# A change to a kernel

A Trainium2 kernel in raw Bass. Each change is traced through the code before it is run; then its result is given, and at the end why.

## The inputs

From the reference program:

~~~python
D_MODEL = 1024
BATCH = 1
SEQ = 512
DEPTH = 1
GRID_W = 64
CTX_LEN = 256
D_MIX = D_MODEL
RET_DIM = 64
RET_WIDTH = D_MIX // 2
RET_HEADS = RET_WIDTH // RET_DIM
RWKV_DIM = 64
RWKV_WIDTH = D_MIX - RET_WIDTH
RWKV_HEADS = RWKV_WIDTH // RWKV_DIM
DECAY_LORA = 64
ICLR_LORA = 64
GATE_LORA = 128
CHUNK = 128
CONV_W = 3
N_EXPERTS = 16
EC_CAPACITY = 2
D_EXPERT = D_MODEL
ROPE_BASE = 10000.0
NORM_EPS = 1e-6
RWKV_GN_EPS = 64e-5
RET_COLS = 5 * RET_WIDTH
RWKV_SPLITS = (RWKV_WIDTH, RWKV_WIDTH, RWKV_WIDTH, DECAY_LORA, DECAY_LORA, ICLR_LORA, GATE_LORA, GATE_LORA)
RWKV_COLS = sum(RWKV_SPLITS)
D_IN = RET_COLS + RWKV_COLS
DEPTH_2 = 2
N_MIXERS = 3
HEAD_DIM = 64
EPS = 1e-6
NEG_INF = -1e30
A_HEADS = D_MODEL // HEAD_DIM
A_WINDOWS = (128, 512, 2048)
A_DILATIONS = (1, 4, 16)
A_GROUPS = len(A_WINDOWS)
ROPE_THETA = 500000.0
ROPE_DIMS = HEAD_DIM // 4
B_CONV_WIDTH = 3
C_Q_HEADS = D_MODEL // HEAD_DIM
C_KV_HEADS = 4
C_THETA = 10000.0
Q_BLOCK = 128
D_FF = 4 * D_MODEL
def setup_inputs(seed=0):
    out = dict(first_inputs(seed))
    for name, value in second_inputs(seed + 1).items():
        if name != "x":
            out[name + "_2"] = value
    return out
def setup_inputs(seed=0):
    import zlib
    import numpy as np
    out = dict(_drawn_inputs(seed))
    spreads = {}
    factors = {'rwkv_lnx_b': 8.0,
     'norm1_2': 2.787,
     'a_q_gain_2': 8.0,
     'a_k_gain_2': 8.0,
     'norm2_2': 3.792}
    for name, (base, spread) in spreads.items():
        noise = np.random.default_rng([zlib.crc32(name.encode()), seed]).standard_normal(out[name].shape)
        drawn = base * np.exp(spread * noise) if base else spread * noise
        out[name] = __import__('jax').numpy.asarray(drawn.astype(out[name].dtype))
    for name, factor in factors.items():
        out[name] = (out[name] * factor).astype(out[name].dtype)
    return out
~~~

## The kernel

This version passes the check below. Parts that the changes do not touch are left out, as marked.

~~~python
from contextlib import ExitStack
import numpy as np
import concourse.bass as bass
from concourse import mybir
F32 = mybir.dt.float32
F32R = mybir.dt.float32r
U32 = mybir.dt.uint32
ALU = mybir.AluOpType
ACT = mybir.ActivationFunctionType
AX = mybir.AxisListType.X
P = 128
D = 1024
KD = D // P
T = 512
TC = 256
TA = T + TC
NT = T // P
NTC = TC // P
HD = 64
CH = 64
NBC = TC // CH
# ... lines 22 to 28 left out
E_N = 16
CAP = 2 * T // E_N
FF = 4 * D
GRID_W = 64
SLOTS = 5
PW = 256
# ... lines 35 to 41 left out
class Tally:
    def __init__(self, sem):
        self.sem, self.n = sem, 0
    def link(self, eng, ins):
        self.n += 1
        ins.then_inc(self.sem, 1)
        eng.wait_ge(self.sem, self.n)
    def mark(self, ins):
        self.n += 1
        ins.then_inc(self.sem, 1)
    def settle(self, eng):
        eng.wait_ge(self.sem, self.n)
# ... lines 54 to 57 left out
        self.panels, self.landed, self.shape, self.order, self.split = [], [], [], [], []
        self.slot, self.before = [], []
# ... lines 60 to 88 left out
    def add_matrix(self, w, rows, c0, c1, split=True, n_slot=SLOTS):
# ... lines 90 to 95 left out
    def view(self, buf, p, used=False):
# ... lines 97 to 153 left out
def consts():
# ... lines 155 to 177 left out
    turns = (t[:, None] * inv).astype(f).astype(np.float64)
# ... lines 179 to 188 left out
    own = gamma[2 * np.arange(4)[None] + (i // HD)[:, None]]
# ... lines 190 to 213 left out
def param_rows(a):
    rows = [[("c", 8, a["c"]), ("c_ctx", 8, a["c_ctx"]), ("b_mod", 48, a["b_mod"]), ("gains", 32, a["norm_gains"])],
# ... lines 216 to 235 left out
def front(nc, g, a, h_all, h_hi, h_lo):
# ... lines 237 to 257 left out
    step = Tally(sem("front_steps"))
    rows = param_rows(a)
    g.col = {}
    for n, group in enumerate(rows):
        at = 0
# ... lines 263 to 265 left out
    halves = (slice(0, 2), slice(64, 66))
    n_tile = NT + NTC
    with ExitStack() as tmp, nc.Block() as block:
        sb = lambda n, s: tmp.enter_context(nc.sbuf_tensor(n, s, F32))
# ... lines 270 to 277 left out
        part = [tmp.enter_context(nc.psum_tensor(f"mod_part{i}", [66, P], F32)) for i in range(2)]
# ... lines 279 to 300 left out
        def _(act):
            act.dma_start(g.ident[:], a["c_ident"]).then_inc(loaded[0], 16)
            act.wait_ge(padded, 1)
            for n, group in enumerate(rows):
                at = 0
                for name, k, src in group:
                    if name.endswith("_al"):
                        act.dma_start(raw[at:at + 1, n, 0:64], src.rearrange("(k n) -> k n", k=1)).then_inc(loaded[1], 16)
                    else:
                        act.dma_start(raw[at:at + k, n, :], src.rearrange("(k n) -> k n", n=P)).then_inc(loaded[min(n, 1)], 16)
# ... lines 311 to 325 left out
            for k in range(KD):
                act.wait_ge(lat_written, k + 1)
                nc.scalar.copy(h_hi[:, k, lat], h_all[:, k, lat]).then_inc(rounded, 1)
            for k in range(KD + 1):
# ... lines 330 to 333 left out
                if k:
                    act.wait_ge(ctx_written, k)
                    nc.scalar.copy(h_hi[:, k - 1, ctx], h_all[:, k - 1, ctx]).then_inc(rounded, 1)
        @block.tensor
        def _(pe):
            def turn(i):
# ... lines 340 to 349 left out
            pe.wait_ge(loaded[0], 16 * (1 + len(rows[0])))
            nc.tensor.transpose(params[:, 0, :], raw[:, 0, :], g.ident[:]).then_inc(params_turned, 1)
            pe.wait_ge(silu_ready, 1)
            for n in range(n_panel):
# ... lines 354 to 356 left out
                mod_panel(nc, g, part[n % 2], w, halves).then_inc(st.used, 1)
            pe.wait_ge(loaded[1], 16 * (1 + len(rows[1]) + len(rows[2])))
# ... lines 359 to 411 left out
class TokenNorm:
    def __init__(self, nc, g, tmp, name, x, banks, gain, permuted, out=None, shift=None, hi=None, lo=None, xn=None, junk=None):
        sb = lambda n, s: tmp.enter_context(nc.sbuf_tensor(name + n, s, F32))
        self.nc, self.g, self.x, self.banks, self.gain, self.shift = nc, g, x, banks, gain, shift
        self.out, self.hi, self.lo = out, hi, lo
        self.order = "c (j p) -> c j p" if permuted else "c (p j) -> c j p"
# ... lines 418 to 425 left out
        self.step = Tally(g.sem(name + "_steps"))
# ... lines 427 to 441 left out
    def scale(self, dve, j):
# ... lines 443 to 445 left out
        halves = self.x[:, j].rearrange("p (c t) -> p c t", c=2)
        self.nc.vector.tensor_scalar(self.xn[:, j], halves, c, None, ALU.mult).then_inc(self.scaled, 1)
    def turn(self, pe):
# ... lines 449 to 464 left out
    def lower(self, dve, k):
# ... lines 466 to 469 left out
        else:
            dve.wait_ge(self.rounded, k + 1)
            ins = self.nc.vector.scalar_tensor_tensor(self.lo[:, k], src, self.gain(k), self.hi[:, k].bitcast(F32), ALU.mult, ALU.subtract)
        ins.then_inc(self.written, 1)
class PostNorm:
    def __init__(self, nc, g, tmp, name, col, y, row, banks):
        sb = lambda n, s: tmp.enter_context(nc.sbuf_tensor(name + n, s, F32))
# ... lines 477 to 484 left out
        self.step = Tally(g.sem(name + "_steps"))
# ... lines 486 to 489 left out
    def spread_out(self, dve):
        self.nc.vector.tensor_tensor(self.diag[:], self.g.ident[:].unsqueeze(1).to_broadcast([P, KD, P]),
                                     self.col.unsqueeze(2).to_broadcast([P, KD, P]), ALU.mult).then_inc(self.diag_ready, 1)
    def rows(self, pe):
# ... lines 494 to 524 left out
    def add(self, dve, j, x, x_ready):
# ... lines 526 to 529 left out
        halves = x[:, j].rearrange("p (c t) -> p c t", c=2)
        self.nc.vector.scalar_tensor_tensor(halves, self.y[:, j], c, halves, ALU.mult, ALU.add).then_inc(x_ready, 1)
# ... lines 532 to 539 left out
    step = Tally(sem("ret_rope_steps"))
# ... lines 541 to 612 left out
def retention_states(nc, g, q_tok, k_tok, v_tok, qT, kT, S, fade, hop):
# ... lines 614 to 618 left out
    step = Tally(sem("ret_state_steps"))
    n_chunk = NTC + NT
    jobs = [(x, hp) for hp in range(4) for x in "qk"]
    with ExitStack() as tmp, nc.Block() as block:
# ... lines 623 to 626 left out
        def _(pe):
            def turn(n):
# ... lines 629 to 685 left out
def retention(nc, g, qT, kT, v_tok, gates, S, near, reach, latT):
# ... lines 687 to 697 left out
    step = Tally(sem("ret_norm_steps"))
    head = lambda e: slice(HD * e, HD * (e + 1))
# ... lines 700 to 815 left out
def conv(nc, dve, step, g, idx, out, parts, n=P):
# ... lines 817 to 828 left out
def rwkv_project(nc, g, hT, low, rkv, loads, prep_of):
# ... lines 830 to 832 left out
    step = Tally(sem("rw_conv_steps"))
# ... lines 834 to 839 left out
    with ExitStack() as tmp, nc.Block() as block:
        acc = [tmp.enter_context(nc.psum_tensor(f"rw_in{i}", [P, T], F32)) for i in range(6)]
        prep_banks = [tmp.enter_context(nc.psum_tensor(f"rw0_p{i}", [P, T], F32)) for i in range(2)]
        prep = prep_of([prep_banks] * 4)
# ... lines 844 to 945 left out
class RwkvPrep:
    def __init__(self, nc, g, hp, f, low, par, restart, temps, banks):
        nm = f"rw{hp}_"
        self.nc, self.g, self.hp, self.f, self.low, self.par, self.restart = nc, g, hp, f, low, par, restart
# ... lines 950 to 964 left out
        self.step = Tally(g.sem(nm + "prep_steps"))
# ... lines 966 to 1002 left out
        dst = (self.sg + (self.ic,))[i]
# ... lines 1004 to 1012 left out
    def exps(self, act, d):
# ... lines 1014 to 1019 left out
        self.nc.scalar.activation(f.pn[:, d, :].unsqueeze(2), b3[:, :, mid:mid + 1], ACT.Exp, scale=DECAY).then_inc(self.exps_out, 1)
# ... lines 1021 to 1036 left out
        V = self.nc.vector
# ... lines 1038 to 1040 left out
        V = self.nc.vector
# ... lines 1042 to 1046 left out
        V, sg, (e0, e1, e2) = self.nc.vector, self.sg[d], self.ex[d]
# ... lines 1048 to 1058 left out
        V, f = self.nc.vector, self.f
# ... lines 1060 to 1064 left out
        V = self.nc.vector
# ... lines 1066 to 1073 left out
        V, f, (e0, e1, e2) = self.nc.vector, self.f, self.ex[d]
# ... lines 1075 to 1079 left out
    def carries(self, dve, d):
        V, f = self.nc.vector, self.f
        NB = TA // CH
        dve.wait_ge(self.exps_out, 4 * d + 1)
        self.step.link(dve, V.tensor_tensor(f.pe[:, d], f.pc[:, d], f.pn[:, d], ALU.mult))
        for s0, s1, n0 in ((0, NB - 1, 1),) if d == 0 else ((1, NBC, 0), (NBC + 1, NB, NBC), (0, 1, NB - 1)):
# ... lines 1086 to 1088 left out
class RwkvOut:
    def __init__(self, nc, g, hp, f, low, par, latT, banks):
        nm = f"rwo{hp}_"
        self.nc, self.g, self.hp, self.f, self.low, self.par, self.latT, self.banks = nc, g, hp, f, low, par, latT, banks
# ... lines 1093 to 1102 left out
        self.step = Tally(g.sem(nm + "steps"))
# ... lines 1104 to 1140 left out
    def finish(self, dve, i):
        V, step, d = self.nc.vector, self.step, i // 3
# ... lines 1143 to 1150 left out
        if i % 3 == 0:
            dve.wait_ge(self.rooted, d + 1)
            ins = V.scalar_tensor_tensor(y, y, self.col("lnx_w"), self.sq[:, d], ALU.mult, ALU.mult)
        elif i % 3 == 1:
            ins = V.scalar_tensor_tensor(y, y, self.col("lnx_b"), self.f.bonus, ALU.add, ALU.add)
        else:
            dve.wait_ge(self.gated, d + 1)
            ins = V.tensor_tensor(y, y, self.banks[2][d][:], ALU.mult)
        step.mark(ins)
class ModPanels:
    def __init__(self, nc, g, hp, rows, part, banks):
        nm = f"rwm{hp}_"
        self.nc, self.g, self.hp, self.rows = nc, g, hp, rows
        self.n_panel = D // PW
        self.p0 = g.stream.taken
        self.kept = g.sem(nm + "rows_kept")
        self.turned = g.sem(nm + "turned")
        self.step = Tally(g.sem(nm + "steps"))
        self.halves = (slice(0, 2), slice(64, 66))
        self.part = part[0:98, 0:self.n_panel * HD].rearrange("r (n c) -> r n c", n=self.n_panel)
        self.turn = [b[:, 0:2 * self.n_panel].rearrange("p (n c) -> p n c", c=2) for b in banks]
    def rows_of(self, pe, lo, hi):
        for u in range(lo, hi):
            n, k = u // KD, u % KD
            if k == 0:
                self.w = self.g.stream.take(pe)
            for i in range(4):
                last = self.nc.tensor.matmul(self.part[32 * i:32 * i + 2, n], self.g.silu[:, k, :], self.w[:, k, i * HD:(i + 1) * HD],
                                             start=(k == 0), stop=(k == KD - 1))
            if k == KD - 1:
                last.then_inc(self.g.stream.used, 1)
    def keep(self, act):
        act.wait_ge(self.g.stream.used, self.p0 + self.n_panel)
        for i in range(4):
            last = self.nc.scalar.copy(self.rows[self.halves[i // 2], :, HD * (i % 2):HD * (i % 2 + 1)], self.part[32 * i:32 * i + 2])
        last.then_inc(self.kept, 1)
    def transpose(self, pe):
        pe.wait_ge(self.kept, 1)
        for i in range(2 * self.n_panel):
            h = self.halves[i % 2]
            last = self.nc.tensor.transpose(self.turn[i % 2][:, i // 2], self.rows[h, i // 2, :], self.g.ident[h, h])
        last.then_inc(self.turned, 1)
    def add(self, dve):
        V, g, hp, step = self.nc.vector, self.g, self.hp, self.step
        dve.wait_ge(self.turned, 1)
        c0 = (2 + hp) * KD
        for ins in mod_add(self.nc, g, c0, self.turn):
            step.mark(ins)
        step.settle(dve)
        gains = lambda i: g.cols[:, g.col["gains"] + i * KD:g.col["gains"] + (i + 1) * KD]
        if hp == 2:
            step.link(dve, V.tensor_scalar(g.ffn_scale[:], g.mod[:, c0:c0 + KD, :], 1.0, None, ALU.add))
            step.mark(V.tensor_tensor(g.ffn_scale[:], g.ffn_scale[:], gains(2).unsqueeze(2).to_broadcast([P, KD, 2]), ALU.mult))
        elif hp in (0, 3):
            step.mark(V.tensor_tensor(g.post[:, hp // 3], g.mod[:, c0:c0 + KD, 0], gains(1 + 2 * (hp // 3)), ALU.mult))
def rwkv_scan(nc, g, hp, f, tri, prep_of, out_of):
    sem = g.sem
    nm = f"rws{hp}_"
    NB, NL = TA // CH, T // CH
    LV = 5
    pe_done = [sem(nm + f"pe_jobs{d}") for d in range(2)]
    dve_done = [sem(nm + f"dve_jobs{d}") for d in range(2)]
    act_done = [sem(nm + f"act_jobs{d}") for d in range(2)]
    pool_done = [sem(nm + f"masks{d}") for d in range(2)]
    v_placed = sem(nm + "v_placed")
    v_turned = sem(nm + "v_turned")
    zeroed = sem(nm + "other_heads_zeroed")
    step = Tally(sem(nm + "steps"))
    order = [list(range(NB)), list(range(NBC - 1, -1, -1)) + list(range(NB - 1, NBC - 1, -1))]
# ... lines 1220 to 1227 stand in the diff
        RB = b_("RB", NL)
        Vt = tmp.enter_context(nc.sbuf_tensor(nm + "Vt", [P, NB, CH], F32))
        spare = g.weight_spare[:]
        at = 0
        def carve(slots):
            nonlocal at
            x = spare[:, at:at + slots * CH].rearrange("p (s t) -> p s t", t=CH)
            at += slots * CH
            return x
        both = [carve(2 * NB).rearrange("p (s h) t -> p s h t", h=2) for _ in range(2)]
        M, MT = ([both[d][:, :, i] for d in range(2)] for i in range(2))
        RK = [carve(NL) for _ in range(2)]
        Bt = b_("Bt")
        T1, ZV = AK, WV
# ... lines 1242 to 1267 stand in the diff
                yield 1, n + i
            for i in range(n):
                yield 1, i
                yield 0, n + i
        def four_tiles():
            for s in range(0, NB, 2):
                yield 0, s
                yield 1, s
                yield 0, s + 1
                yield 1, s + 1
        def two_tiles(first):
            for s in range(0, NB, 2):
                yield 0, s
                yield 1, s
            for s in range(1, NB, 2):
                yield first, s
                yield 1 - first, s
        @block.tensor
        def _(pe):
            mm = nc.tensor.matmul
            dve = lambda d, job: pe.wait_ge(dve_done[d], dve_jobs.index(job) + 1)
            act = lambda d, job: pe.wait_ge(act_done[d], act_jobs.index(job) + 1)
            def product(name, d, x, xs, y, ys, outs, cells):
                for h, s in cells:
                    last = mm(cell(d, name, *outs(h, s), NB // 2), at(x[d], *xs(h, s)), at(y[d], *ys(h, s)), start=True, stop=True)
                return last
            def turn(name, d, src):
                for h, s in both_heads(NB // 2):
                    last = mm(cell(d, name, h, s, NB // 2), src[head(h), chunk(s)], eye(h), start=True, stop=True)
                return last
            def bank_free(name, d):
# ... lines 1299 to 1302 left out
                if name == "V":
                    pe.wait_ge(v_turned, 1)
# ... lines 1305 to 1308 left out
            def run(name, d):
                bank_free(name, d)
                if name in ("SB", "SM"):
                    outs, cells = (left, two_tiles(1)) if name == "SB" else (right, four_tiles())
# ... lines 1313 to 1338 left out
                elif name == "AKV":
                    act(d, "BT")
                    pe.wait_ge(v_turned, 1)
                    for h, s in four_tiles():
                        last = mm(cell(d, name, *right(h, s), NB // 2), AK[d][head(h), s], Vt[head(h), s], start=True, stop=True)
                elif name[0] == "T":
                    lv = int(name[1])
                    pe.wait_ge(pool_done[d], lv)
                    if lv == 1:
                        act(d, "M0")
                    else:
                        dve(d, f"M{lv - 1}")
                    last = product(name, d, E[lv % 2], left, M, left, right, four_tiles())
                elif name[0] == "M":
                    lv = int(name[1])
                    act(d, name.replace("M", "T"))
                    if lv == 1:
                        act(d, "AKV")
                    else:
                        dve(d, f"N{lv - 1}")
                    last = product(name, d, MT, right, T1, right, left, four_tiles())
                elif name[0] == "N":
                    lv = int(name[1])
                    act(d, name.replace("N", "T"))
                    if lv > 1:
                        dve(d, f"N{lv - 1}")
                    last = product(name, d, T1, right, MT, right, right, two_tiles(0))
                elif name == "XA":
                    act(d, "AT")
                    dve(d, "N4")
                    last = product(name, d, MT, right, At, right, left, four_tiles())
                elif name == "XV":
                    dve(d, "N4")
                    last = product(name, d, MT, right, WV, right, left, four_tiles())
                elif name == "ZA":
                    pe.wait_ge(pool_done[d], LV)
# ... lines 1375 to 1387 stand in the diff
                    last = product(name, d, XA, left, Bt, own, own, both_heads(NB // 2))
                elif name == "H":
                    dve(d, "YV")
                    for h, s in both_heads(NB // 2):
                        dst = cell(d, name, h, s, NB // 2)
                        mm(dst, Bt[d][head(h), s], at(XV[d], *left(h, s)), start=True, stop=False)
                        last = mm(dst, Kt[d][head(h), s], Vt[head(h), s], start=False, stop=True)
                elif name == "RP":
                    dve(d, "G")
                    for h, s in both_heads(NL // 2):
                        last = mm(cell(d, name, h, s, NL // 2), at(XA[d], *left(h, NBC + s)), RB[d][head(h), s], start=True, stop=True)
                elif name[0] == "S":
                    n = int(name[1:])
                    dve(d, "H")
                    dve(d, f"S{n - 1}")
# ... lines 1403 to 1418 stand in the diff
            if prep:
                prep.decay(pe, 0)
            for d in range(2):
                run("SR", d)
                run("KT", d)
            bank_free("V", 0)
            for h, s in both_heads(NB // 2):
                last = mm(cell(0, "V", h, s, NB // 2), f.v[head(h), chunk(s)], eye(h), start=True, stop=True)
            last.then_inc(v_placed, 1)
            for job in pe_jobs[5:]:
                if prep and job == "BT":
                    prep.decay(pe, 1)
                elif prep and job == "AKV":
                    prep.gate(pe)
                elif prep and job == "T1":
                    prep.head_sums(pe)
# ... lines 1435 to 1462 stand in the diff
                out.load(sp)
            st.load_until(sp, p0 + mods.n_panel)
# ... lines 1465 to 1480 stand in the diff
                    a, b = order[d][0], order[d][1]
                    V.tensor_copy(S[d][:, b], H[d][:, a]).then_inc(dve_done[d], 1)
# ... lines 1483 to 1520 stand in the diff
                for d in range(2):
                    run(job, d)
                if prep and job == "SR":
                    prep.squares(dve)
                    prep.accumulate(dve, 0)
                    prep.keys(dve)
                    prep.bound(dve)
                elif prep and job == "N1":
                    dve.wait_ge(v_turned, 1)
                    prep.keep_bonus(dve)
                    prep.norm_keys(dve)
                elif prep and job == "N2":
                    dve.wait_ge(pe_done[0], pe_jobs.index("BT") + 1)
                    prep.scale_rows(dve, 0)
# ... lines 1535 to 1545 stand in the diff
                elif out and job in states[0:7]:
                    out.finish(dve, states.index(job))
            mods.add(dve)
        @block.scalar
        def _(act):
# ... lines 1551 to 1573 stand in the diff
                if prep and job == "M0":
                    prep.sigmoid(act, 1)
                elif prep and job == "BT":
                    prep.sigmoid(act, 2)
                elif prep and job == "T1":
                    prep.root(act)
                elif prep and job == "T2":
# ... lines 1581 to 1591 stand in the diff
                            zero = g.ident[head(1 - h), chunk(h)].unsqueeze(1).to_broadcast([HD, NB, CH])
                            nc.scalar.copy(GT[d][head(1 - h), :, h], zero).then_inc(zeroed, 1)
                    mods.keep(act)
        @block.gpsimd
        def _(pool):
            for lv in range(1, LV + 1):
                for d in range(2):
                    if lv == 1:
                        pool.wait_ge(dve_done[d], dve_jobs.index("SB") + 1)
                    if lv >= 3:
                        pool.wait_ge(pe_done[d], pe_jobs.index(f"T{lv - 2}") + 1)
                    nc.gpsimd.tensor_tensor(E[lv % 2][d][:], AT[d][:], tri[:, 2 + lv, d].unsqueeze(1).to_broadcast([P, NB, CH]),
                                            ALU.mult).then_inc(pool_done[d], 1)
                if prep and lv == 4:
                    pool.wait_ge(pe_done[0], pe_jobs.index("KT") + 1)
                    prep.scale_keys(pool, 0)
            if prep:
                pool.wait_ge(pe_done[0], pe_jobs.index("AT") + 1)
                prep.scale_normed(pool, 0)
                pool.wait_ge(pe_done[1], pe_jobs.index("AT") + 1)
                prep.scale_keys(pool, 1)
                prep.scale_normed(pool, 1)
def rwkv_out(nc, g, hp, f, low, par, latT):
    st = g.stream
    with ExitStack() as tmp, nc.Block() as block:
        acc = [tmp.enter_context(nc.psum_tensor(f"rwo{hp}_p{i}", [P, T], F32)) for i in range(6)]
# ... lines 1618 to 1641 left out
def project_rows(nc, g, name, part, x, norm_of, x_after=None, xn=None, junk=None, begun=None):
# ... lines 1643 to 1704 left out
def project_mixed(nc, g, name, xT, hi, lo, x, x_loads, loads, post_of, norm_of):
# ... lines 1706 to 1714 left out
    with ExitStack() as tmp, nc.Block() as block:
# ... lines 1716 to 1746 left out
        def _(act):
            st.round_until(act, p0 + 1)
            for k in range(KD):
                nc.scalar.copy(hi[:, k], xT[:, k]).then_inc(rounded, 1)
# ... lines 1751 to 1791 left out
def router(nc, g, h2T, w_r, pick, tokrow, tokcol, xsT, selT, h2, sel):
# ... lines 1793 to 1809 left out
    step = Tally(sem("router_steps"))
    rounds = CAP // 8
    with ExitStack() as tmp, nc.Block() as block:
        sb = lambda n, s, dt=F32: tmp.enter_context(nc.sbuf_tensor("router_" + n, s, dt))
# ... lines 1814 to 1816 left out
        rows = sb("logit_rows", [E_N, T])
# ... lines 1818 to 1821 left out
        bank = [tmp.enter_context(nc.psum_tensor(f"router_b{i}", [P, 512], F32)) for i in range(8)]
        logit, turn, both = bank[0], bank[1], bank[2:4]
# ... lines 1824 to 1874 left out
        def _(act):
            def round_tokens(i):
                act.wait_ge(tok_turned, i + 1)
                nc.scalar.copy(by_row(h2[0], i), from_turn(i)).then_inc(tok_rounded, 1)
# ... lines 1879 to 1884 left out
            for k in range(KD):
                act.wait_ge(gathered, k + 1)
                nc.scalar.copy(xsT[:, k, 0:512], bank[4 + k % 4][:]).then_inc(stored, 1)
        @block.vector
        def _(dve):
# ... lines 1890 to 1897 left out
            V.tensor_copy(rows[:], turn[0:E_N, :]).then_inc(logits_kept, 1)
# ... lines 1899 to 1934 left out
def expert_order():
    order = [("gate_up", e) for e in range(3)]
# ... lines 1937 to 1942 left out
def early_steps():
    steps = [[] for _ in expert_order()]
    at = expert_order().index
    for unit, n in ((("gate_up", 1), 0), (("gate_up", 2), 2), (("gate_up", 3), 4), (("down", 0), 6)):
# ... lines 1947 to 1950 left out
        for i, unit in enumerate(units):
            steps[at(unit)] += [(first, 2 * i), (first, 2 * i + 1)]
    return steps
def experts(nc, g, xsT, ye, selT, h2, sel):
# ... lines 1955 to 1957 left out
    order = expert_order()
# ... lines 1959 to 1968 left out
    with ExitStack() as tmp, nc.Block() as block:
# ... lines 1970 to 1973 left out
        turn = [tmp.enter_context(nc.psum_tensor(f"moe_t{i}", [P, 4, P], F32)) for i in range(2)]
# ... lines 1975 to 1986 left out
        def _(pe):
            last_turned = -1
            def early(t, i):
# ... lines 1990 to 1997 left out
                bank = turn[n % 2][:].rearrange("p k t -> p (k t)")
# ... lines 1999 to 2063 left out
        def _(act):
            for e in range(E_N):
# ... lines 2066 to 2068 left out
                for h in range(2):
                    by_row = gu[:, e % 2, :, h * 64:(h + 1) * 64].rearrange("t k p -> t p k")
                    nc.scalar.copy(by_row, acc[e % 2][h][:].rearrange("t (p k) -> t p k", k=KD)).then_inc(copied, 1)
                for i in range(2):
# ... lines 2073 to 2075 left out
                    nc.scalar.activation(silu[:, i], turn[i][:, :, 0:CAP], ACT.Silu).then_inc(silued, 1)
        @block.vector
        def _(dve):
            def hide(e):
                q = e // 2
                for i in range(2):
# ... lines 2082 to 2084 left out
                    nc.vector.tensor_tensor(hid[:, q % 2, e % 2, 4 * i:4 * i + 4, :], silu[:, i], turn[i][:, :, CAP:P], ALU.mult).then_inc(hidden, 1)
            def keep(t):
                for i, (first, n) in enumerate(steps[t]):
                    u = int(counts[t]) + i
                    bank = turn[n % 2][:].rearrange("p k t -> p (k t)")
                    dve.wait_ge(stepped, u + 1)
                    if first is None:
                        nc.vector.tensor_copy(xsT[:, n, 512:1024], bank).then_inc(step_kept, 1)
                        continue
                    part = xsT[:, n, 0:512]
                    if first == 0:
                        dve.wait_ge(st.used, gate_up_done(E_N // 2 - 1))
                        nc.vector.tensor_copy(part, bank).then_inc(step_kept, 1)
                    else:
                        dve.wait_ge(step_kept, u - 7)
                        nc.vector.tensor_tensor(part, part, bank, ALU.add).then_inc(step_kept, 1)
# ... lines 2101 to 2186 left out
def dilated(nc, g, f, groups, acc, spill, tables, restore, moves, num, md, o_tok, o_hi, o_lo):
# ... lines 2188 to 2211 left out
    step = Tally(sem("a_steps"))
# ... lines 2213 to 2221 left out
        n, hp, i, s = units[u]
        return range(2 * i, 2 * i + 2) if is_near(n) else range(NT)
    with ExitStack() as tmp, nc.Block() as block:
# ... lines 2225 to 2254 left out
        def _(pe):
            w = None
            tp_free, pv_free = None, None
            def project(m):
# ... lines 2259 to 2265 left out
                if m >= N_SLOT:
                    if j == 0:
                        pe.wait_ge(o_lowered, 4)
                    left = lambda a, i: (o_hi, o_lo)[a][0][:, i, j * P:(j + 1) * P]
# ... lines 2270 to 2317 left out
            def turn(u, e):
# ... lines 2319 to 2384 left out
        def _(act):
            def empty(m):
# ... lines 2387 to 2409 left out
                nc.scalar.copy((f.q, f.k, groups[n].v)[part % 3][:, j, :], flat(acc[j][:])).then_inc(emptied, 1)
# ... lines 2411 to 2413 left out
            def write_q(n, hp):
# ... lines 2415 to 2417 left out
                nc.scalar.copy(f.qT[:, hp, HALO:HALO + T], flat(tp[:])).then_inc(q_written, 1)
# ... lines 2419 to 2426 left out
            def copy(u, e):
                n = 2 * u + e
                act.wait_ge(turned, n + 1)
                if n >= 2:
                    act.wait_ge(applied, n - 1)
                nc.scalar.copy(f.pT[e][:], tp[:]).then_inc(copied, 1)
# ... lines 2433 to 2435 left out
            def round_out(half, c):
                act.wait_ge(o_turned, 4 * half + c + 1)
                nc.scalar.copy(o_hi[half][:, c], flat((sc[c % 2] if half else tp)[:])).then_inc(o_rounded, 1)
# ... lines 2439 to 2476 left out
        def _(dve):
# ... lines 2478 to 2509 left out
            def scale(i, h=slice(0, GH)):
# ... lines 2511 to 2521 left out
                if n_head == GH:
                    rows = x.rearrange("p j (h d) -> p (j h) d", d=HD)
# ... lines 2524 to 2669 left out
def mlp_order():
    NP, quarters = D // PW, FF // D
    order = [(1, 0, n) for n in range(NP)]
# ... lines 2673 to 2679 left out
def mlp(nc, g, nm, yT, x, norm_of=None, store=None):
    sem, st = g.sem, g.stream
    p0 = st.taken
    NP = D // PW
    order = mlp_order()
# ... lines 2685 to 2690 left out
    with ExitStack() as tmp, nc.Block() as block:
# ... lines 2692 to 2736 left out
        def _(act):
            st.round_until(act, p0 + 2)
            for t, (kind, q, n) in enumerate(order):
# ... lines 2740 to 2742 left out
                if kind == 1:
# ... lines 2744 to 2749 left out
                    nc.scalar.copy(hid_hi[:, q % 2, c], hid[:, q % 2, c]).then_inc(rounded, 1)
# ... lines 2751 to 2797 left out
def gated_conv(nc, g, yT, z_hi, z_lo):
# ... lines 2799 to 2803 left out
    step = Tally(sem("gc_steps"))
    n_chunk = D // PW
    with ExitStack() as tmp, nc.Block() as block:
# ... lines 2807 to 2831 left out
        def _(act):
            def split(c):
                act.wait_ge(emptied, c + 1)
                nc.scalar.copy(z_hi[:, 2 * c:2 * c + 2], z[:, c % 2]).then_inc(rounded, 1)
# ... lines 2836 to 2880 left out
def program(nc, a, out):
    with ExitStack() as ctx:
        g = Buffers()
        g.sb = lambda n, s, dt=F32: ctx.enter_context(nc.sbuf_tensor(n, s, dt))
        g.sb_in = lambda stack, n, s, dt=F32: stack.enter_context(nc.sbuf_tensor(n, s, dt))
# ... lines 2886 to 2895 left out
            return nc.alloc_sbuf_tensor_at(name, shape, dtype, offset=nc.sbuf_base - size if side == "left" else nc.sbuf_top)
# ... lines 2897 to 2925 left out
        for hp in range(4):
# ... lines 2927 to 2964 left out
        with ExitStack() as first:
            latT = g.sb_in(first, "latT", [P, KD, T])
            lat_lo = g.twin("latT_lo", [P, KD, T], F32R)
            with ExitStack() as mix:
# ... lines 2969 to 2973 left out
                with ExitStack() as ret:
# ... lines 2975 to 2978 left out
                    states = g.sb_in(ret, "ret_states", [P, 2, 4, NT, HD])
# ... lines 2980 to 2995 left out
                buf = lambda stack, n, shape: g.sb_in(stack, "rw_" + n, [P] + shape)
# ... lines 2997 to 2999 left out
                tri = buf(rw, "tri", [9, 2, CH])
# ... lines 3001 to 3006 left out
                R, Y, bonus = buf(rw, "R", [2, T]), buf(rw, "Y", [2, T]), buf(rw, "bonus", [T])
# ... lines 3008 to 3043 left out
            halves = lambda x: [x[:, 4 * i:4 * i + 4, :].rearrange("p k t -> p (k t)") for i in range(2)]
            st.slots[SLOTS:] = [g.weight_spare[:, i * KD * PW:(i + 1) * KD * PW] for i in range(2)] + halves(latT) + halves(lat_spare)
            by_token = lambda x: x.rearrange("(p j) d -> p j d", j=NT)
            with ExitStack() as moe:
# ... lines 3048 to 3078 left out
                quarters = xsT[:].rearrange("p (j c) t -> p j c t", c=2)
# ... lines 3080 to 3084 left out
            with ExitStack() as att:
# ... lines 3086 to 3113 left out
                for j, lo, hi, first in ((0, 0, HALO, T - HALO), (0, HALO, P, 0), (1, 0, P, HALO), (2, 0, P, HALO + P), (3, 0, P, HALO + 2 * P)):
                    rows = slice(first // NT, (first + hi - lo) // NT)
# ... lines 3116 to 3168 left out
~~~

## The check

Each version is built for the chip and then run in the instruction-level simulator with its race detector on. The run must end, and the outputs must be finite and agree with the reference within bounds. A version can fail by a data race, a semaphore race, a deadlock, NaN or inf, wrong values, a read of memory that it has not written, or a refusal by the build. The simulator fills memory that was never written with NaN and refuses most reads of bytes that still belong to an earlier tile.

## Change 1, to the kernel above

~~~diff
--- before.py
+++ after.py
@@ -1220,8 +1220,8 @@
     states = [f"S{n}" for n in range(1, NB - 1)]
     pe_jobs = ["SB", "SM", "SK", "SR", "KT", "M0", "BT", "AKV", "T1", "M1", "N1", "T2", "M2", "N2", "T3", "M3", "N3", "T4", "AT", "N4",
                "XA", "XV", "ZA", "ZV", "YA", "YV", "G", "H", "RP"] + states + ["Y"]
-    dve_jobs = ["SB", "SM", "SK", "SR", "M1", "N1", "M2", "N2", "M3", "N3", "N4", "YA", "YV", "G", "H", "RP"] + ["S0"] + states
-    act_jobs = ["KT", "M0", "BT", "AKV", "T1", "T2", "T3", "T4", "AT", "XA", "XV", "ZA", "ZV", "Y"]
+    dve_jobs = ["SB", "SM", "SK", "SR", "M1", "N1", "M2", "N2", "M3", "N3", "N4", "XV", "ZV", "YA", "YV", "G", "H", "RP"] + ["S0"] + states
+    act_jobs = ["KT", "M0", "BT", "AKV", "T1", "T2", "T3", "T4", "AT", "XA", "ZA", "Y"]
     with ExitStack() as tmp, nc.Block() as block:
         b_ = lambda n, s=NB: [tmp.enter_context(nc.sbuf_tensor(f"{nm}{n}{d}", [P, s, CH], F32)) for d in range(2)]
         AT, AK, E1, E0, WV, Kt = (b_(n) for n in ("AT", "AK", "E1", "E0", "WV", "Kt"))
@@ -1242,26 +1242,26 @@
         XA, XV = AT, E0
         At, GT, H, Rp, S = M, both, AK, WV, E1
         E = [E0, E1]
-        bank = [[tmp.enter_context(nc.psum_tensor(f"{nm}q{r}{b}", [P, T], F32)) for b in range(2)] for r in range(3)]
+        bank = [tmp.enter_context(nc.psum_tensor(f"{nm}q{r}", [P, 2, T], F32)) for r in range(3)]
         prep_banks = [tmp.enter_context(nc.psum_tensor(f"{nm}p{b}", [P, T], F32)) for b in range(2)]
         prep = prep_of([prep_banks] * 4) if prep_of else None
         out = out_of([prep_banks] * 3) if out_of else None
         st, p0 = g.stream, g.stream.taken
         turns = [("SB", 0), ("SB", 1), ("SM", 0), ("SM", 1), ("SK", 0), ("SK", 1), ("SR", 0), ("KT", 0), ("SR", 1), ("KT", 1), ("V", 0)]
-        turns += [(job, d) for job in pe_jobs[5:] for d in range(2)]
+        turns += [(job, d) for job in pe_jobs[5:-1] for d in range(2)]
         region = {turn: i % 3 for i, turn in enumerate(turns)}
-        mods = ModPanels(nc, g, hp, f.Y[0:66, 1].rearrange("r (n c) -> r n c", c=P), bank[region["S1", 1]][1], prep_banks)
+        mods = ModPanels(nc, g, hp, f.Y[0:66, 1].rearrange("r (n c) -> r n c", c=P), bank[region["S1", 1]][:, 1], prep_banks)
+        y_bank = [bank[region[turn]][:, 1] for turn in (("S1", 0), ("S2", 0))]
         head = lambda h: slice(HD * h, HD * (h + 1))
         chunk = lambda s: slice(CH * s, CH * (s + 1))
-        part = lambda d, name, b, n=NB // 2: bank[region[name, d]][b][:, 0:n * CH].rearrange("p (s t) -> p s t", t=CH)
-        cell = lambda d, name, h, i, n: bank[region[name, d]][i // n][head(h), (i % n) * CH:(i % n + 1) * CH]
+        part = lambda d, name, n=NB // 2: bank[region[name, d]][:, :, 0:n * CH].rearrange("p b (s t) -> p b s t", t=CH)
+        two_banks = lambda x: x.rearrange("p (b s) t -> p b s t", b=2)
+        cell = lambda d, name, h, i, n: bank[region[name, d]][head(h), i // n, (i % n) * CH:(i % n + 1) * CH]
         eye = lambda h: g.ident[head(h), head(h)]
         own = lambda h, s: (h, s)
         left = lambda h, s: (h, NB // 2 * (h ^ s & 1) + s // 2)
         right = lambda h, s: (h ^ s & 1, NB // 2 * h + s // 2)
         at = lambda x, row, s: x[head(row), s]
-        halves = [slice(0, NB // 2), slice(NB // 2, NB)]
-        half_lat = [slice(0, NL // 2), slice(NL // 2, NL)]
         def both_heads(n):
             for i in range(n):
                 yield 0, i
@@ -1375,13 +1375,13 @@
                     act(d, "XA")
                     last = product(name, d, E[LV % 2], left, XA, left, right, four_tiles())
                 elif name == "ZV":
-                    act(d, "XV")
+                    dve(d, "XV")
                     last = product(name, d, E[LV % 2], left, XV, left, right, four_tiles())
                 elif name == "YA":
                     act(d, "ZA")
                     last = product(name, d, MT, right, T1, right, left, four_tiles())
                 elif name == "YV":
-                    act(d, "ZV")
+                    dve(d, "ZV")
                     last = product(name, d, MT, right, ZV, right, left, four_tiles())
                 elif name == "G":
                     dve(d, "YA")
@@ -1403,16 +1403,23 @@
                     s = order[d][n]
                     if n == 1:
                         pe.wait_ge(zeroed, 2 + 2 * d)
-                    last = mm(bank[region[name, d]][0][:, 0:HD], GT[d][:, s].rearrange("p h t -> p (h t)"), S[d][:, s], start=True, stop=True)
-                elif name == "Y":
+                    last = mm(bank[region[name, d]][:, 0, 0:HD], GT[d][:, s].rearrange("p h t -> p (h t)"), S[d][:, s], start=True, stop=True)
+                last.then_inc(pe_done[d], 1)
+            def latent(d, h, s):
+                return y_bank[d][head(h), (s - NBC) * CH:(s - NBC + 1) * CH]
+            def outputs(n):
+                for d in range(2):
                     dve(d, "RP")
-                    dve(d, states[-1])
-                    for h, s in both_heads(NL // 2):
-                        dst = cell(d, name, h, s, NL // 2)
-                        mm(dst, at(XV[d], *left(h, NBC + s)), RB[d][head(h), s], start=True, stop=False)
-                        mm(dst, Vt[head(h), NBC + s], RK[d][head(h), s], start=False, stop=False)
-                        last = mm(dst, S[d][head(h), NBC + s], Rp[d][head(h), s], start=False, stop=True)
-                last.then_inc(pe_done[d], 1)
+                    dve(d, f"S{n - 1}")
+                quarters = [(h, d, order[d][n]) for h, d in ((0, 0), (1, 1), (1, 0), (0, 1))]
+                for h, d, s in quarters:
+                    mm(latent(d, h, s), at(XV[d], *left(h, s)), RB[d][head(h), s - NBC], start=True, stop=False)
+                for h, d, s in quarters:
+                    mm(latent(d, h, s), Vt[head(h), s], RK[d][head(h), s - NBC], start=False, stop=False)
+                last = {}
+                for h, d, s in quarters:
+                    last[d] = mm(latent(d, h, s), S[d][head(h), s], Rp[d][head(h), s - NBC], start=False, stop=True)
+                return last
             for job in pe_jobs[0:3]:
                 for d in range(2):
                     run(job, d)
@@ -1435,28 +1442,31 @@
                 elif prep and job == "T2":
                     prep.bonus_sums(pe)
                 if job == "Y":
-                    run(job, 0)
                     if out:
                         pe.wait_ge(out.step.sem, 7)
                     elif prep:
                         pe.wait_ge(prep.bonus_kept, 1)
+                    last = outputs(NB - 1)
+                    for d in range(2):
+                        last[d].then_inc(pe_done[d], 1)
                     mods.transpose(pe)
-                    run(job, 1)
                     continue
                 for d in range(2):
                     run(job, d)
                 if out and job == "AT":
                     out.sums(pe, prep.bonus_kept if prep else None)
-                elif out and job == "ZA":
+                elif out and job == "ZV":
                     out.square_sums(pe)
                 elif out and job == "YV":
                     out.gates(pe)
-                elif job in states[0:4]:
-                    n = states.index(job)
-                    mods.rows_of(pe, 4 * n, 4 * n + 4)
-                elif job in states[-4:]:
-                    n = states[-4:].index(job) + 4
-                    mods.rows_of(pe, 4 * n, 4 * n + 4)
+                elif job in states:
+                    n = int(job[1:])
+                    if n >= NBC:
+                        outputs(n)
+                    if n <= 4:
+                        mods.rows_of(pe, 4 * n - 4, 4 * n)
+                    elif n >= 7:
+                        mods.rows_of(pe, 4 * n - 12, 4 * n - 8)
         @block.sync
         def _(sp):
             if out:
@@ -1465,16 +1475,14 @@
         @block.vector
         def _(dve):
             V = nc.vector
-            mask = lambda i, d, n: tri[:, i, d].unsqueeze(1).to_broadcast([P, n, CH])
+            mask = lambda i, d, n=NB // 2: tri[:, i, d].unsqueeze(1).unsqueeze(1).to_broadcast([P, 2, n, CH])
+            unit = lambda rows: tri[rows, 8, 0].unsqueeze(1).unsqueeze(1).to_broadcast([rows.stop - rows.start, 2, NB // 2, CH])
             def run(name, d):
                 own = lambda job: dve.wait_ge(dve_done[d], dve_jobs.index(job) + 1)
                 if name == "SM":
                     dve.wait_ge(pe_done[d], pe_jobs.index(name) + 1)
-                    for b, c in enumerate(halves):
-                        step.mark(V.tensor_tensor(MT[d][:, c], part(d, name, b), mask(2, d, NB // 2), ALU.mult))
-                    step.settle(dve)
-                    two = tri[:, 8, 0].unsqueeze(1).to_broadcast([P, NB, CH])
-                    V.tensor_tensor(MT[d], MT[d], two, ALU.add).then_inc(dve_done[d], 1)
+                    step.link(dve, V.tensor_tensor(two_banks(MT[d]), part(d, name), mask(2, d), ALU.mult))
+                    V.tensor_tensor(two_banks(MT[d]), two_banks(MT[d]), unit(slice(0, P)), ALU.add).then_inc(dve_done[d], 1)
                     return
                 if name == "S0":
                     own("H")
@@ -1483,38 +1491,33 @@
                     return
                 dve.wait_ge(pe_done[d], pe_jobs.index(name) + 1)
                 if name in ("SB", "SK"):
-                    for b, c in enumerate(halves):
-                        last = V.tensor_tensor((AT if name == "SB" else AK)[d][:, c], part(d, name, b), mask(0, d, NB // 2), ALU.mult)
+                    last = V.tensor_tensor(two_banks((AT if name == "SB" else AK)[d][:]), part(d, name), mask(0, d), ALU.mult)
                 elif name == "SR":
                     for b, dst in enumerate((RB, RK)):
-                        last = V.tensor_tensor(dst[d][:], part(d, name, b, NL), mask(1, d, NL), ALU.mult)
+                        last = V.tensor_tensor(dst[d][:], part(d, name, NL)[:, b], tri[:, 1, d].unsqueeze(1).to_broadcast([P, NL, CH]), ALU.mult)
                 elif name[0] in "MN":
                     lv = int(name[1])
                     buf = M if name[0] == "M" else MT
                     own(f"{name[0]}{lv - 1}" if lv > 1 else "SM")
-                    for b, c in enumerate(halves):
-                        last = V.tensor_tensor(buf[d][:, c], buf[d][:, c], part(d, name, b), ALU.add)
+                    last = V.tensor_tensor(two_banks(buf[d][:, :]), two_banks(buf[d][:, :]), part(d, name), ALU.add)
+                elif name in ("XV", "ZV"):
+                    last = V.tensor_copy(two_banks((XV if name == "XV" else ZV)[d][:]), part(d, name))
                 elif name in ("YA", "YV"):
+                    own("XV")
                     buf = XA if name == "YA" else XV
-                    for b, c in enumerate(halves):
-                        last = V.tensor_tensor(buf[d][:, c], buf[d][:, c], part(d, name, b), ALU.add)
+                    last = V.tensor_tensor(two_banks(buf[d][:, :]), two_banks(buf[d][:, :]), part(d, name), ALU.add)
                 elif name == "G":
-                    two = tri[:, 8, 0].unsqueeze(1).to_broadcast([P, NB // 2, CH])
-                    for b, c in enumerate(halves):
-                        for h in range(2):
-                            last = V.tensor_tensor(GT[d][head(h), c, h], part(d, name, b)[head(h)], two[head(h)], ALU.add)
+                    for h in range(2):
+                        last = V.tensor_tensor(two_banks(GT[d][head(h), :, h]), part(d, name)[head(h)], unit(head(h)), ALU.add)
                 elif name == "H":
-                    for b, c in enumerate(halves):
-                        carry = f.carry[:, d, c].unsqueeze(2).to_broadcast([P, NB // 2, CH])
-                        last = V.tensor_tensor(H[d][:, c], part(d, name, b), carry, ALU.mult)
+                    carry = f.carry[:, d].rearrange("p (b s) -> p b s", b=2).unsqueeze(3).to_broadcast([P, 2, NB // 2, CH])
+                    last = V.tensor_tensor(two_banks(H[d][:]), part(d, name), carry, ALU.mult)
                 elif name == "RP":
-                    for b, c in enumerate(half_lat):
-                        r = f.R[:, d, c.start * CH:c.stop * CH].rearrange("p (s t) -> p s t", t=CH)
-                        last = V.tensor_tensor(Rp[d][:, c], part(d, name, b, NL // 2), r, ALU.add)
+                    last = V.tensor_tensor(two_banks(Rp[d][:, 0:NL]), part(d, name, NL // 2), f.R[:, d].rearrange("p (b s t) -> p b s t", b=2, t=CH), ALU.add)
                 elif name[0] == "S":
                     n = int(name[1:])
                     s, s1 = order[d][n], order[d][n + 1]
-                    last = V.scalar_tensor_tensor(S[d][:, s1], bank[region[name, d]][0][:, 0:HD], f.carry[:, d, s:s + 1], H[d][:, s],
+                    last = V.scalar_tensor_tensor(S[d][:, s1], bank[region[name, d]][:, 0, 0:HD], f.carry[:, d, s:s + 1], H[d][:, s],
                                                   ALU.mult, ALU.add)
                 last.then_inc(dve_done[d], 1)
             for job in dve_jobs:
@@ -1535,11 +1538,11 @@
                     prep.carries(dve, 0)
                 elif prep and job == "N3":
                     prep.accumulate(dve, 1)
-                elif prep and job == "N4":
+                elif prep and job == "ZV":
                     dve.wait_ge(pe_done[1], pe_jobs.index("BT") + 1)
                     prep.scale_rows(dve, 1)
                     prep.carries(dve, 1)
-                if out and job == "N4":
+                if out and job == "XV":
                     out.centre(dve)
                 elif out and job == "YA":
                     out.variance(dve)
@@ -1551,23 +1554,19 @@
             def run(name, d):
                 act.wait_ge(pe_done[d], pe_jobs.index(name) + 1)
                 if name == "Y":
-                    for b, c in enumerate(half_lat):
-                        last = nc.scalar.copy(f.Y[:, d, c.start * CH:c.stop * CH].rearrange("p (s t) -> p s t", t=CH), part(d, name, b, NL // 2))
+                    last = nc.scalar.copy(f.Y[:, d], y_bank[d])
                 else:
                     if name == "XA":
                         act.wait_ge(pool_done[d], LV)
-                    dst = {"KT": Kt, "M0": M, "BT": Bt, "AKV": WV, "AT": At, "XA": XA, "XV": XV, "ZA": T1, "ZV": ZV}.get(name, T1)[d]
-                    for b, c in enumerate(halves):
-                        last = nc.scalar.copy(dst[:, c], part(d, name, b))
+                    dst = {"KT": Kt, "M0": M, "BT": Bt, "AKV": WV, "AT": At, "XA": XA}.get(name, T1)[d]
+                    last = nc.scalar.copy(two_banks(dst[:, :]), part(d, name))
                 last.then_inc(act_done[d], 1)
             if prep:
                 prep.sigmoid(act, 0)
             for d in range(2):
                 run("KT", d)
             act.wait_ge(v_placed, 1)
-            for b, c in enumerate(halves):
-                last = nc.scalar.copy(Vt[:, c], part(0, "V", b))
-            last.then_inc(v_turned, 1)
+            nc.scalar.copy(two_banks(Vt[:]), part(0, "V")).then_inc(v_turned, 1)
             for job in act_jobs[1:]:
                 for d in range(2):
                     run(job, d)
@@ -1581,11 +1580,10 @@
                     prep.exps(act, 0)
                 elif prep and job == "AT":
                     prep.exps(act, 1)
-                if out and job == "XV":
+                if out and job == "ZA":
                     out.squares(act)
-                elif out and job == "ZV":
                     out.root(act)
-                if job == "ZV":
+                if job == "ZA":
                     for d in range(2):
                         for h, after in ((0, "XA"), (1, "YV")):
                             act.wait_ge(pe_done[d], pe_jobs.index(after) + 1)
~~~

### Trace

1. Hunks in order, with NB=12, NL=8, NBC=4, KD=8, T=512.
 - Job lists: XV and ZV move from `act_jobs` to `dve_jobs`.
 - PSUM: `bank` becomes three `[P, 2, T]` tensors. Y leaves `turns`, `y_bank` is added, and `part` and `cell` are re-indexed.
 - PE ZV and YV waits: `act` becomes `dve`.
 - PE Y: the old job is split into `outputs(n)`, run per chunk and accumulating into `y_bank`.
 - PE loop: the Y block puts both increments before `mods.transpose`. `square_sums` moves to ZV, and `rows_of` is re-indexed.
 - DVE: two-bank operands, XV/ZV copies and merged loops. `scale_rows` 1 moves to ZV and `centre` to XV.
 - ACT: the Y copy reads `y_bank[d]`, the other copies are merged, and squares, root, zeroing and keep now follow ZA.

2. PSUM space and regions. One `[P, 2, 512]` F32 tensor is 4 KiB per partition, so three take six banks. With two prep banks the total is eight, which fits.
 For job index j≥5 the turn index is 11+2(j-5)+d. S1 has j=29, so turns 59 and 60 give regions 2 and 0. S2 d0 is turn 61, region 1.
 Hence `y_bank[0]` is bank[2][:,1], `y_bank[1]` is bank[1][:,1], and the ModPanels rows use bank[0][:,1]. The three are distinct. S jobs write only `[:, 0, 0:HD]`, so they never touch these second halves.

3. Are those halves free when `outputs` first writes them? Region 2 last held H d1 (turn 56) and region 1 held RP d1 (turn 58). `outputs` has `dve(d, "RP")` for both d, and RP follows H in `dve_jobs`, so both evacuations are covered. That closes it.

4. Accumulation bits. For one n, the four (h,d) quarters use two banks and two partition halves, so each bank × quadrant has one open group.
 The Trainium skill (PSUM page) says `first_mm` clears bits over the bank × written quadrants and not data. The next n's `start=True` therefore leaves finished columns intact.
 Trips: n=4 uses S3, which wrote order[d][4]. n=7 uses S6. n=11 uses S10. For d=0 the chunks are 4..11; for d=1 they are 11 down to 4. All eight 64-column cells, 512 columns, are written before the ACT copy reads `y_bank[d]`.

5. Do matmuls from different row tiles share a bank × quadrant? In `latent`, h selects both the operand row half and the output half, so the two halves land in different quadrants of one bank. It closes.

6. XV and ZV on Vector. `XV = E0`, which Pool writes at levels 2 and 4 and T2/T4 read. DVE waits for pe_done of XV, which follows T4 on PE, and T4 waited for `pool_done` 4. The PE reader ZV has `dve(d, "XV")`, and YV has `dve(d, "ZV")`. The in-place add in YV has `own("XV")`. The YA add reads XA, written by ACT, and PE YA waited for `act(d, "ZA")`, later than XA on ACT.
 The lines of `bank_free` that pick the consumer are left out, so its lookup is not settled here.

7. Operand legality. `two_banks` gives `[P, 2, 6, 64]`, a partition dim plus three free dims. The PSUM side steps 512 between banks. The advanced-details page of the Trainium skill says one instruction may read several PSUM banks. Each TensorTensor has at most one PSUM input. GT's strided output is `[64, 2, 6, 64]`. In the carry, 12 columns split as 2×6. Shapes agree.

8. Can the moved ACT work deadlock? ACT: ZA, squares, root, zeroing (waits pe XA and YV), keep. PE: ZV, square_sums, YA, YV, with YA needing `act(d, "ZA")`, which is earlier than squares. DVE: XV, centre, ZV, YA, variance. If squares needs centre, square_sums needs squares, variance needs square_sums and root needs variance, the chain runs forward. Apart from `bank_free`, YV needs only DVE ZV. The insides of these `out` methods are left out. No cycle shows in the printed lines.

9. `rows_of` counts: n=1..4 give units 0..16; n=7 gives 16..20, and n=10 gives 28..32. All 32 units are covered, as before, so `stream.used` reaches p0+4 after S10. `mods.keep` then proceeds, and PE needs nothing from it until `transpose`. It closes.

10. The Y tail. The rows buffer is `f.Y[0:66, 1].rearrange("r (n c) -> r n c", c=P)`, that is, partitions 0..65 of `f.Y[:, 1]`, with 4×128 columns.
 `keep` on ACT writes partitions 0..1 and 64..65 there and increments `kept`. `transpose` on PE has `pe.wait_ge(self.kept, 1)` and reads `self.rows[h, i // 2, :]` in eight instructions. So f.Y[:,1] holds the modulation rows until the last transpose has read them.

11. Who overwrites them? ACT job Y with d=1: `act.wait_ge(pe_done[d], pe_jobs.index(name) + 1)`, a value of 40 on pe_done[1], then `nc.scalar.copy(f.Y[:, d], y_bank[d])`. It writes all 128 partitions and 512 columns of f.Y[:,1], including the four partitions.
 Which instruction takes pe_done[1] to 40? `last[d].then_inc(pe_done[d], 1)`, attached to the final matmul of `outputs(NB - 1)`. That matmul precedes `mods.transpose(pe)` in the PE stream.
 In the old code `run(job, 1)` came after the transposes, so its increment also covered those reads.

12. Does any other wait order the copy behind the transposes? ACT has passed `keep`, and the d=0 copy waits only for pe_done[0]=40, likewise incremented before the transposes. `mods.turned` is waited for by DVE in `mods.add`, not by ACT. The printed ACT `run` has no further wait.
 PE's own order only puts the transposes after the signalling matmul, which says nothing about their completion when ACT acts on the signal. The 00-overview page of the Trainium skill says engines run in parallel and synchronize only through semaphores. The PE read and the ACT write of f.Y[0:2,1] and f.Y[64:66,1] are therefore unordered.

13. Could the hidden stream or the out wait help? `pe.wait_ge(out.step.sem, 7)` is on PE before `outputs` and protects earlier readers only. Neither it nor `bonus_kept` follows the transposes. The suspicion stands.

14. Weighing. The job move, regions, accumulation and indices hold in the printed lines. The certain fault is the write-after-read hazard between ACT's Y copy for d=1 and PE's ModPanels transposes, present in every scan and independent of timing for a race detector. Damaged modulation columns would be a secondary effect. The forecast is that the race detector reports the unordered access to f.Y.

Verdict before the run: it fails with a data race (chance of passing: 4 in 100).

### Result

The version failed with a data race.

~~~text
RaceCondition: Single-core race (core 0)
WRITE(rw_Y) without proper synchronization with prior op WRITE(rw_Y) which is Activation instruction #181, but this WRITE is only synchronized with Activation instructions through #180.
Prior Instruction I-5056 : ACT TensorCopy wait:S[panels_used]>=32 out=[dt.float32@rw_Y_set+512:[[1024, 2], [128, 4], [1, 64]]] in=[dt.float32@rws0_q0_set+512:[[1024, 2], [1, 256]]] 
Current Instruction I-5063 : ACT TensorCopy wait:S[rws0_pe_jobs1]>=40 out=[dt.float32@rw_Y_set+512:[[1024, 128], [1, 512]]] in=[dt.float32@rws0_q1_set+512:[[1024, 128], [1, 512]]]  update:S[rws0_act_jobs1]++1
~~~

## Why change 1 failed

Another version passed the same check. Against the failing version:

~~~diff
--- before.py
+++ after.py
@@ -1250,7 +1250,7 @@
         turns = [("SB", 0), ("SB", 1), ("SM", 0), ("SM", 1), ("SK", 0), ("SK", 1), ("SR", 0), ("KT", 0), ("SR", 1), ("KT", 1), ("V", 0)]
         turns += [(job, d) for job in pe_jobs[5:-1] for d in range(2)]
         region = {turn: i % 3 for i, turn in enumerate(turns)}
-        mods = ModPanels(nc, g, hp, f.Y[0:66, 1].rearrange("r (n c) -> r n c", c=P), bank[region["S1", 1]][:, 1], prep_banks)
+        mods = ModPanels(nc, g, hp, Kt[0][0:66].rearrange("r s t -> r (s t)")[:, 0:T].rearrange("r (n c) -> r n c", c=P), bank[region["S1", 1]][:, 1], prep_banks)
         y_bank = [bank[region[turn]][:, 1] for turn in (("S1", 0), ("S2", 0))]
         head = lambda h: slice(HD * h, HD * (h + 1))
         chunk = lambda s: slice(CH * s, CH * (s + 1))
~~~

The message names two ACT writes to `rw_Y`. I-5056 is the first of the four copies in `ModPanels.keep` (wait `panels_used>=32`, two partitions, four groups of 64 columns). I-5063 is the Y copy for d=1, waiting `rws0_pe_jobs1>=40`. Both hit f.Y[:,1], the home of the panel rows.

Deciding rule, from the message: a later write must be synchronized with the earlier one, even when both are ACT instructions. The value 40 is S1 at index 29, Y at 39, plus one. Change 1 attaches that increment to `outputs(NB - 1)`, ahead of `mods.transpose(pe)`. In the passing kernel `run(job, 1)` stood after the transposes. These wait for `kept`, so 40 implied that keep was complete. Now it implies ACT only through #180.

The repair puts the rows in `Kt[0]`: 12×64 = 768 columns, 512 used. The last printed reader of Kt is H. Keep's wait on `stream.used` follows H through PE's later S10 panels. The shared memory is gone, which is a cure.

Chip: not run. The Trainium skill calls ACT's queue strict FIFO, which does not settle the ACT pair. The unreported pair, PE transposes reading while the Y copy writes, is unordered across engines and a real hazard.

The trace in hindsight. Steps 10 and 11 decided it: the row buffer in f.Y[:,1] and the increment moved ahead of `mods.transpose`.

Step 12 stops short at "ACT has passed `keep`": that holds in program order, but ACT has only issued those copies, and 40 covers ACT through #180 while the first keep copy is #181. So the trace missed the reported write-write pair. Its own pair, PE read against ACT write, follows from the same lines but is not in the message; the repair removes both.

Recounted and right: regions 2, 0 and 1; wait value 40; 32 panel units. The message confirms q0 as keep's source and q1 as the d=1 source. Steps 6 and 8 left `bank_free` and the `out` methods open; the repaired version's pass settles them for the simulator only.

To carry over. When a semaphore increment is moved ahead of work that it used to follow, list every earlier access that later waiters inherited through it, including writes by the waiting engine itself to the same buffer.
